# A change to a kernel

A Trainium2 kernel in Tile. Each change is traced through the code before it is run; then its result is given, and at the end why.

## The inputs

From the reference program:

~~~python
D_MODEL = 1024
BATCH = 1
SEQ = 1024
DEPTH = 1
GRID_W = 64
CTX_LEN = 256
N_HEADS = 8
N_KV_HEADS = 2
HEAD_DIM = 64
GQA_GROUP = N_HEADS // N_KV_HEADS
ATT_WIDTH = N_HEADS * HEAD_DIM
KV_WIDTH = N_KV_HEADS * HEAD_DIM
CONV_WIDTH = D_MODEL - ATT_WIDTH
CONV_GROUPS = 8
CONV_K = 3
WINDOW = 128
BLOCK = 128
ROPE_THETA = 10000.0
N_EXPERTS = 16
EC_CAPACITY_FACTOR = 2
D_EXPERT = 1024
EPS = 1e-6
IN_WIDTH = ATT_WIDTH + 2 * KV_WIDTH + 3 * CONV_WIDTH
SPLIT_POINTS = [ATT_WIDTH, ATT_WIDTH + KV_WIDTH, ATT_WIDTH + 2 * KV_WIDTH,
                ATT_WIDTH + 2 * KV_WIDTH + CONV_WIDTH, ATT_WIDTH + 2 * KV_WIDTH + 2 * CONV_WIDTH]
kernel_name = "hybrid_dit_swa_shortconv_ecmoe"
_drawn_inputs = setup_inputs
def setup_inputs(seed: int = 0) -> dict:
    key = jax.random.key(seed)
    ks = jax.random.split(key, 17)
    D = D_MODEL
    nrm = jax.random.normal
    f32 = jnp.float32
    return {
        "x": nrm(ks[0], (BATCH, SEQ, D), f32),
        "c": nrm(ks[1], (BATCH, D), f32),
        "ctx": nrm(ks[2], (BATCH, CTX_LEN, D), f32),
        "c_ctx": nrm(ks[3], (D,), f32),
        "w_ada": nrm(ks[4], (DEPTH, D, 6 * D), f32) * (0.5 * D ** -0.5),
        "b_ada": nrm(ks[5], (DEPTH, 6 * D), f32) * 0.01,
        "g_mix": 1.0 + 0.1 * nrm(ks[6], (DEPTH, D), f32),
        "w_in": nrm(ks[7], (DEPTH, D, IN_WIDTH), f32) * D ** -0.5,
        "conv_w": nrm(ks[8], (DEPTH, CONV_K, CONV_WIDTH), f32) * CONV_K ** -0.5,
        "sink": nrm(ks[9], (DEPTH, N_HEADS), f32),
        "w_out": nrm(ks[10], (DEPTH, D, D), f32) * D ** -0.5,
        "g_ffn": 1.0 + 0.1 * nrm(ks[11], (DEPTH, D), f32),
        "w_router": nrm(ks[12], (DEPTH, D, N_EXPERTS), f32) * D ** -0.5,
        "w_gate": nrm(ks[13], (DEPTH, N_EXPERTS, D, D_EXPERT), f32) * D ** -0.5,
        "w_up": nrm(ks[14], (DEPTH, N_EXPERTS, D, D_EXPERT), f32) * D ** -0.5,
        "w_down": nrm(ks[15], (DEPTH, N_EXPERTS, D_EXPERT, D), f32) * D_EXPERT ** -0.5,
        "g_final": 1.0 + 0.1 * nrm(ks[16], (D,), f32),
    }
def setup_inputs(seed=0):
    import zlib
    import numpy as np
    out = dict(_drawn_inputs(seed))
    spreads = {}
    factors = {'ctx': 3.72, 'b_ada': 4.745, 'sink': 8.0, 'g_ffn': 3.268}
    for name, (base, spread) in spreads.items():
        noise = np.random.default_rng([zlib.crc32(name.encode()), seed]).standard_normal(out[name].shape)
        drawn = base * np.exp(spread * noise) if base else spread * noise
        out[name] = __import__('jax').numpy.asarray(drawn.astype(out[name].dtype))
    for name, factor in factors.items():
        out[name] = (out[name] * factor).astype(out[name].dtype)
    return out
~~~

## The kernel

This version passes the check below. Parts that the changes do not touch are left out, as marked.

~~~python
import math
import numpy as np
import concourse.bass as bass
import concourse.tile as tile
from concourse import mybir
from concourse._compat import with_exitstack
F32 = mybir.dt.float32
F32R = mybir.dt.float32r
BF = mybir.dt.bfloat16
I32 = mybir.dt.int32
AF = mybir.ActivationFunctionType
OP = mybir.AluOpType
AX = mybir.AxisListType
ET = mybir.EngineType
D = 1024
# ... lines 16 to 19 left out
NE = 16
CAP = 128
EPS = 1e-6
NT = S // 128
KC = D // 128
# ... lines 25 to 29 left out
NADD = 6
class Slots:
# ... lines 32 to 36 left out
    def get(self, shape, dtype, name, slot=None):
        assert slot is not None or self.free_list, sorted(self.names.values())
        i = self.free_list.pop(0) if slot is None else slot
        self.count += 1
        self.names[i] = name
        t = self.pool.tile([128, 2048], dtype, tag=f"slot{i}", name=f"{name}_{self.count}")
        return shaped(t, shape), i
    def put(self, *slots):
        for s in slots:
            assert s not in self.free_list
            self.free_list.append(s)
            self.names.pop(s, None)
def shaped(t, shape):
    v = t[:, :math.prod(shape)]
    if len(shape) == 2:
        v = v.rearrange("p (a b) -> p a b", a=shape[0])
    elif len(shape) == 3:
        v = v.rearrange("p (a b c) -> p a b c", a=shape[0], b=shape[1])
    return v
def weave(streams):
    left = [[g, 0.0, total] for g, total in streams]
    while left:
        s = min(left, key=lambda q: q[1] / q[2])
        try:
            s[1] += next(s[0])
        except StopIteration:
            left.remove(s)
def steps(*gens):
    for g in gens:
        yield from g
@with_exitstack
def tile_layer(ctx, tc, x, c, cx, c_ctx, w_ada, b_ada, g_mix, w_in, conv_w, sink, w_out, g_ffn,
               w_router, w_gate, w_up, w_down, g_final, rope, amask, ident_in, triu_in, iota_in, out):
    nc = tc.nc
    consts = ctx.enter_context(tc.tile_pool(name="consts", bufs=1))
    big = ctx.enter_context(tc.tile_pool(name="big", bufs=1))
    work = ctx.enter_context(tc.tile_pool(name="work", bufs=1))
    psum = ctx.enter_context(tc.tile_pool(name="psum", bufs=1, space=bass.MemoryType.PSUM))
    dram = ctx.enter_context(tc.tile_pool(name="dram", bufs=1, space=bass.MemoryType.DRAM))
    ctx.enter_context(tc.manual_schedule(engines={ET.PE}))
    slots = Slots(big, NSLOT)
    x_t = x.rearrange("o (t p) d -> (o t) p d", p=128)
    cx_t = cx.rearrange("o (t p) d -> (o t) p d", p=128)
    out_t = out.rearrange("o (t p) d -> (o t) p d", p=128)
    wada_k = w_ada.rearrange("o (k p) f -> (o k) p f", p=128)
    win_v = w_in.rearrange("o (k p) f -> p (o k) f", p=128)
    wout_v = w_out.rearrange("o (k p) f -> p (o k) f", p=128)
# ... lines 84 to 90 stand in the diff
        return w4(name, shape, dtype, "wm")
    def p2(i, name):
        return psum.tile([128, 2, 512], F32, tag=f"P{i}", name=name)
    def p1(i, name):
        return psum.tile([128, 512], F32, tag=f"C{i}", name=name)
    flip = [0]
    def p1n(name, n=2):
        flip[0] = (flip[0] + 1) % n
        return p1(flip[0], name)
    mm = nc.tensor.matmul
    def load_pair(src, i, name):
        t, s = slots.get((2, D), F32, name)
        nc.sync.dma_start(t, src.rearrange("o (t p) d -> p (o t) d", p=128)[:, 2 * i:2 * i + 2, :])
        return t, s
    wa = []
    def wa_load(k):
        t, s = slots.get((2 * D,), F32, "wa")
        nc.sync.dma_start(t, wada_k[k][:, 0:2 * D])
        wa.append((t, s))
    wa_load(0)
    ident = consts.tile([128, 128], F32, name="ident")
    nc.sync.dma_start(ident, ident_in)
    small = consts.tile([128, 128], F32, name="small")
    nc.sync.dma_start(small[0:8], c.rearrange("o (k p) -> (o k) p", p=128))
    nc.sync.dma_start(small[8:16], c_ctx.rearrange("(k p) -> k p", p=128))
    nc.sync.dma_start(small[16:64], b_ada.rearrange("o (k p) -> (o k) p", p=128))
# ... lines 117 to 127 stand in the diff
    wkv_r, s_wkvr = slots.get((8, 256), F32, "wkvr")
    nc.sync.dma_start(wkv_r, win_v[:, :, QW:768])
    xp = [load_pair(x, i, "xt") for i in range(2)]
    ropet = work.tile([128, NT, 3, 32], F32, tag="early", name="ropet")
    nc.sync.dma_start(ropet, rope)
    ssq = consts.tile([128, 16], F32, name="ssq")
    rstd = consts.tile([128, 16], F32, name="rstd")
    mhalf = consts.tile([128, 1], F32, name="mhalf")
    nc.vector.memset(mhalf, -0.5)
    ntmp = consts.tile([128, 2, 16], F32, name="ntmp")
    ones_b = consts.tile([128, 128], BF, name="ones_b")
    nc.vector.memset(ones_b, 1.0)
    ones_f = consts.tile([128, 1], F32, name="ones_f")
    nc.vector.memset(ones_f, 1.0)
    smallT = consts.tile([128, 92], F32, name="smallT")
    ps = p1n("ps_small")
    nc.tensor.transpose(ps[:, :92], small[:92], ident[:92, :92])
    nc.vector.tensor_copy(smallT, ps[:, :92])
    badaT = smallT[:, 32:64]
    gmixT = smallT[:, 64:72]
    convT_w = smallT[:, 72:84]
    gffnT = smallT[:, 84:92]
    silu_c = consts.tile([128, 16], F32, name="silu_c")
    nc.scalar.activation(silu_c, smallT[:, 0:16], AF.Silu)
    cst = consts.tile([128, 8, 4], F32R, name="cst")
    for j in range(2):
        sl = silu_c[:, 8 * j:8 * j + 8]
# ... lines 155 to 159 left out
    def rsqrt(col):
        a, y = ntmp[:, 0, col:col + 1], rstd[:, col:col + 1]
        nc.gpsimd.tensor_scalar(a, ssq[:, col:col + 1], 1.0 / D, EPS, op0=OP.mult, op1=OP.add)
        nc.gpsimd.tensor_tensor(y, a, mhalf, op=OP.pow)
    def squares(tiles, c0):
        n = len(tiles)
        for i, t in enumerate(tiles):
            nc.scalar.activation(w4("junk"), t, AF.Square, accum_out=ssq[:, c0 + i:c0 + i + 1])
        a = ntmp[:, 0, c0:c0 + n]
        nc.gpsimd.tensor_scalar(a, ssq[:, c0:c0 + n], 1.0 / D, EPS, op0=OP.mult, op1=OP.add)
        nc.gpsimd.tensor_tensor(rstd[:, c0:c0 + n], a, mhalf.to_broadcast([128, n]), op=OP.pow)
    def normed(tiles, c0):
        for i, t in enumerate(tiles):
            nc.vector.tensor_scalar(t, t, rstd[:, c0 + i:c0 + i + 1], None, op0=OP.mult)
# ... lines 174 to 178 left out
    def split(name, src, shape):
        hi, s1 = slots.get(shape, F32R, name + "h")
        lo, s2 = slots.get(shape, F32R, name + "l")
        nc.scalar.copy(hi, src)
        nc.vector.tensor_tensor(lo, src, hi.bitcast(F32), op=OP.subtract)
        return hi, lo, s1, s2
    pm = [p2(0, "pm0"), p2(1, "pm1")]
    for k in range(KC):
        t, s = wa[k]
        hi, s1 = slots.get((2 * D,), F32R, "wah")
        lo, s2 = slots.get((2 * D,), F32R, "wal")
        parts = 1 if k < KC - 1 else 2
        for i in range(parts):
            cols = slice(i * 2 * D // parts, (i + 1) * 2 * D // parts)
            nc.scalar.copy(hi[:, cols], t[:, cols])
            nc.vector.tensor_tensor(lo[:, cols], t[:, cols], hi[:, cols].bitcast(F32), op=OP.subtract)
            for w, first, last in ((hi, k == 0, False), (lo, False, k == KC - 1)):
                for n in range(4 * i // parts, 4 * (i + 1) // parts):
                    mm(pm[n // 2][:4, n % 2, :], cst[:, k, :], w[:, n * 512:(n + 1) * 512], start=first, stop=last)
        slots.put(s, s1, s2)
    mrow = slots.get((4, 512), F32, "mrow")
    for n in range(4):
        (nc.scalar.copy if n % 2 else nc.vector.tensor_copy)(mrow[0][:4, n], pm[n // 2][:4, n % 2, :])
# ... lines 202 to 204 left out
    for j in range(16):
        nc.tensor.transpose(pmT[:, 4 * j:4 * j + 4], mflat[:4, j * 128:(j + 1) * 128], ident[:4, :4])
    slots.put(mrow[1])
    mparts = work.tile([128, 16, 2, 2], F32, tag="sa", name="mparts")
    nc.vector.tensor_copy(mparts.rearrange("p j a b -> p (j a b)"), pmT[:, :64])
    pmTv = work.tile([128, 16, 2], F32, tag="lgT", name="pmTv")
    nc.vector.tensor_tensor(pmTv, mparts[:, :, :, 0], mparts[:, :, :, 1], op=OP.add)
    mshift = consts.tile([128, 8, 2], F32, name="mshift")
    mscale = consts.tile([128, 8, 2], F32, name="mscale")
    for j in (1, 0):
        nc.vector.tensor_tensor(mshift[:, :, j], pmTv[:, 0:8, j], smallT[:, 16:24], op=OP.add)
        nc.vector.tensor_tensor(mscale[:, :, j], pmTv[:, 8:16, j], smallT[:, 24:32], op=OP.add)
        nc.vector.scalar_tensor_tensor(mscale[:, :, j], mscale[:, :, j], 1.0, gmixT, op0=OP.add, op1=OP.mult)
    normed(tiles_of([ctx_tiles]), 8)
    wkv_h, skv1 = slots.get((8, 256), F32R, "wkvh")
    wkv_l, skv2 = slots.get((8, 256), F32R, "wkvl")
    for i in range(2):
        ks = slice(4 * i, 4 * i + 4)
        nc.scalar.copy(wkv_h[:, ks], wkv_r[:, ks])
        nc.vector.tensor_tensor(wkv_l[:, ks], wkv_r[:, ks], wkv_h[:, ks].bitcast(F32), op=OP.subtract)
    slots.put(s_wkvr)
    xp += [load_pair(x, 2 + i, "xt") for i in range(2)]
    sinkb = consts.tile([128, NH], F32, name="sinkb")
    sink8 = consts.tile([128, NH], F32, name="sink8")
    nc.sync.dma_start(sinkb, sink.partition_broadcast(128).rearrange("p o h -> p (o h)"))
    nc.vector.tensor_scalar(sink8, sinkb, -1.0, None, op0=OP.mult)
    def hT_slots(n, name):
        return [slots.get((4, n), F32R, name + a) for a in ("h", "l", "h", "l")]
    def build_hT(tiles, j, hT, k, mem=None):
        n = 128 * len(tiles)
        ps = p1n("ps_xt", 3)
        for i, t in enumerate(tiles):
            nc.tensor.transpose(ps[:, i * 128:(i + 1) * 128], t[:, k * 128:(k + 1) * 128], ident)
# ... lines 238 to 247 stand in the diff
        return hT[2 * g][0][:, kk, tok], hT[2 * g + 1][0][:, kk, tok]
    kcv, s_kc = slots.get((1536,), F32R, "kcv")
    KCx = kcv[:, 0:1024].rearrange("p (a b c) -> p a b c", a=2, b=2)
    VCx = kcv[:, 1024:1536].rearrange("p (a b) -> p a b", a=2)
    vx, s_vx = slots.get((8, 256), F32R, "vx")
    KX, s_kx = zip(*[slots.get((2, S), F32R, "kx") for _ in range(2)])
    def proj_kv(hT, banks, k):
        for i in range(2 * len(banks)):
            hi, lo = hl(hT, k, slice(i * 128, (i + 1) * 128))
            ps = banks[i // 2][:, (i % 2) * 256:(i % 2) * 256 + 256]
            mm(ps, hi, wkv_h[:, k], start=k == 0 and i % 2 == 0, stop=False, skip_group_check=True)
            mm(ps, hi, wkv_l[:, k], start=False, stop=False, skip_group_check=True)
            mm(ps, lo, wkv_h[:, k], start=False, stop=k == KC - 1 and i % 2 == 1, skip_group_check=True)
    def rotary(v, t0, nt, n):
        t12 = w4("t12", (2, nt * n * HD))
        out1, t2 = t12[:, 0], t12[:, 1]
        for i in range(nt):
            m = slice(i * n * HD, (i + 1) * n * HD)
            tab = ropet[:, t0 + i:t0 + i + 1]
            nc.vector.tensor_tensor(out1[:, m].rearrange("p (h d) -> p h d", d=32), v[i].rearrange("p (h d) -> p h d", d=32),
                                    tab[:, :, 0].to_broadcast([128, 2 * n, 32]), op=OP.mult)
            nc.vector.tensor_tensor(t2[:, m].rearrange("p (h d) -> p h d", d=HD), v[i].rearrange("p (h d) -> p h d", d=HD),
                                    tab[:, 0, 1:3].rearrange("p a b -> p (a b)").unsqueeze(1).to_broadcast([128, n, HD]),
                                    op=OP.mult)
        o, t = [q.rearrange("p (h d) -> p h d", d=HD) for q in (out1, t2)]
        nc.vector.tensor_tensor(o[:, :, 0:32], o[:, :, 0:32], t[:, :, 32:64], op=OP.add)
        nc.vector.tensor_tensor(o[:, :, 32:64], o[:, :, 32:64], t[:, :, 0:32], op=OP.add)
        return out1
    def kv_post(bank, vdst, t0, kp):
        v2 = bank.rearrange("p (t c) -> p t c", t=2)
        for i in range(2):
            vin = v2[:, i, 128:256].rearrange("p (a c) -> p a c", a=2)
            vd = vdst[:, i].rearrange("p (a b c) -> p a b c", a=2, b=2)
            nc.scalar.copy(vd[:, :, 0], vin)
            nc.vector.tensor_tensor(vd[:, :, 1], vin, vd[:, :, 0].bitcast(F32), op=OP.subtract)
        if t0 is None:
# ... lines 284 to 288 left out
        hi, lo = [kp[:, a].rearrange("p a (b c) -> p a b c", b=2) for a in range(2)]
        nc.scalar.copy(hi, kin)
        nc.vector.tensor_tensor(lo, kin, hi.bitcast(F32), op=OP.subtract)
        return kp
    def kv_late(half):
        both, s_ = slots.get((2, D), F32R, "kp")
# ... lines 295 to 298 left out
        kps[half, "slot"] = s_
# ... lines 300 to 319 left out
    def wq_split(i):
        g, j = divmod(i, 2)
        if j == 0:
            wq.append([slots.get((4, 512), F32R, "wq" + a) for a in "hl"])
        hi, lo, src = [v[:, 2 * j:2 * j + 2] for v in (wq[g][0][0], wq[g][1][0], wqr[g][0])]
        nc.scalar.copy(hi, src)
        nc.vector.tensor_tensor(lo, src, hi.bitcast(F32), op=OP.subtract)
        if j == 1:
            slots.put(wqr[g][1])
    wqr, kps = [], {}
    def urgent(gen):
        while True:
            with tc.high_priority(offset=1000):
                c = next(gen, None)
            if c is None:
                return
            yield c
    def kv_stream():
        for i in range(3 * KC + LAG):
            n, k = divmod(i, KC)
            if i == 2 * KC:
                slots.put(xp[0][1], xp[1][1])
                hfs, s_hfs = slots.get((4, 512), F32, "hfs")
            if n < 3:
                build_hT(*feeds[n], k, hfs if n == 2 else None)
            m, k = divmod(i - LAG, KC)
            if m >= 0:
                proj_kv(feeds[m][2], banks[m], k)
            yield 1.74 if n else 0.9
            if i == 2:
                norm_tiles(xp[:2], 0)
            if i == 7:
                norm_tiles(xp[2:], 4)
            if i == KC + 1:
                slots.put(ctx_tiles[1])
            if i == KC + LAG:
                slots.put(*[s for _, s in hcT])
                kps["c"] = kv_post(banks[0][0], VCx, None, w4("kp", (2, 4, 128), F32R))
                hT.append(hT_slots(512, "hT"))
                feeds.append(([xp[2 + i // 2][0][:, i % 2] for i in range(4)], 0, hT[1]))
                for g in range(2):
                    r, s_ = slots.get((4, 512), F32, "wqr")
                    nc.sync.dma_start(r, win_v[:, 4 * g:4 * g + 4, 0:QW])
                    wqr.append((r, s_))
            if i == KC + LAG + 4:
                kv_turn(kps["c"], [KCx[:, a] for a in range(2)])
            if i == 2 * KC + 1:
                wq_split(0)
                wq_split(1)
            if i == 3 * KC:
                slots.put(xp[2][1], xp[3][1], s_hfs)
                wq_split(2)
                wq_split(3)
        slots.put(skv1, skv2)
        kv_late(1)
        kv_late(0)
# ... lines 376 to 433 stand in the diff
        half, i = divmod(t, 4)
        ps = p2(1, "ps_q")[:, 0] if t % 2 else p1(3, "ps_q")
        for k in range(KC):
            hi, lo = hl(hT[half], k, slice(i * 128, (i + 1) * 128))
            g, kk = divmod(k, 4)
            mm(ps, hi, wq[g][0][0][:, kk], start=k == 0, stop=False)
            mm(ps, hi, wq[g][1][0][:, kk], start=False, stop=False)
            mm(ps, lo, wq[g][0][0][:, kk], start=False, stop=k == KC - 1)
            yield 0.65
# ... lines 443 to 445 left out
        nc.scalar.activation(qs[:, :, 0, :], tv, AF.Copy, scale=-0.125)
        nc.vector.scalar_tensor_tensor(qs[:, :, 1, :], tv, -0.125, qs[:, :, 0, :].bitcast(F32), op0=OP.mult,
                                       op1=OP.subtract)
        qs_of[t] = qs
    def q_turn(t):
        if t % 2 == 0:
            qT.append(slots.get((2, 8, 128), F32R, "qT"))
        qs = qs_of.pop(t)
        for g in range(2):
            pq = p1n("pq", 3)
            for h in range(4):
                nc.tensor.transpose(pq[:, h * 128:(h + 1) * 128],
                                    qs[:, 4 * g + h].rearrange("p a b -> p (a b)").bitcast(F32), ident)
            nc.scalar.copy(qT[-1][0][:, t % 2, 4 * g:4 * g + 4].rearrange("p a b -> p (a b)"), pq)
    def q_stream():
        for t in range(NT):
            for i, c in enumerate(q_proj(t)):
                yield c
                if t and i == (5 if t == 1 else 5):
                    q_turn(t - 1)
                    yield 0.9
# ... lines 467 to 473 stand in the diff
    mx = consts.tile([128, NT, NH], F32, name="mx")
    esum = consts.tile([128, NT, NH], F32, name="esum")
    rec = consts.tile([128, NT, NH], F32, name="rec")
    prob = {}
    def geometry(b):
        blocks = [t for t in (b - 1, b, b + 1) if 0 <= t < NT]
        return blocks, 128 * (2 + len(blocks))
    def scores(u):
# ... lines 482 to 484 left out
        loc = slice(blocks[0] * 128, (blocks[-1] + 1) * 128)
        sm2, s_sm = slots.get((2, 640), F32, "sm")
        for i in range(2):
            h = 2 * hp + i
            ps = p2(0, "ps_s")
            st = qT[b // 2][0][:, b % 2, h]
            for a in range(2):
                mm(ps[:, 0, 256:512], st, KCx[:, a, kv, :], start=a == 0, stop=a == 1)
            for a in range(2):
                mm(ps[:, 1, 0:W - 256], st, KX[a][:, kv, loc], start=a == 0, stop=a == 1)
            sm = sm2[:, i, :W]
            src = ps.rearrange("p a b -> p (a b)")[:, 256:256 + W]
            dst = sm
            if b == 0:
                mk = maskt.rearrange("p (a b) -> p a b", a=2)[:, :, 0:256]
                dst, src = [v.rearrange("p (a b) -> p a b", a=2) for v in (sm, src)]
            else:
                mk = maskt[:, 0:W]
            nc.vector.tensor_tensor_reduce(dst, src, mk, op0=OP.add, op1=OP.min, scale=1.0,
                                           scalar=sink8[:, h:h + 1], accum_out=mx[:, b, h:h + 1])
            nc.scalar.activation(sm, sm, AF.Exp, bias=mx[:, b, h:h + 1], scale=-1.0,
# ... lines 506 to 508 left out
        hs = slice(2 * hp, 2 * hp + 2)
        r = rec[:, b, hs]
        nc.vector.tensor_tensor(r, sinkb[:, hs], mx[:, b, hs], op=OP.add)
        nc.scalar.activation(r, r, AF.Exp)
        nc.vector.tensor_tensor(r, r, esum[:, b, hs], op=OP.add)
        nc.vector.reciprocal(r, r)
        for i in range(2):
            share = rec[:, b, 2 * hp + i:2 * hp + i + 1]
            if i:
                nc.scalar.activation(sm2[:, i, :W], sm2[:, i, :W], AF.Copy, scale=share)
            else:
                nc.vector.tensor_scalar(sm2[:, i, :W], sm2[:, i, :W], share, None, op0=OP.mult)
        prob[u] = (sm2, s_sm)
    ptf = [0]
    def values(u):
        b, hp = divmod(u, 4)
        kv = hp // 2
# ... lines 526 to 532 stand in the diff
            for a in range(2):
                for n, j in enumerate(js):
                    vt = (VCx[:, j] if j < 2 else vx[:, blocks[j - 2]])[:, kv * 128:(kv + 1) * 128]
                    mm(po, vt, pth[:, a, n * 256:(n + 1) * 256], start=j == 0 and a == 0, stop=j == nb - 1 and a == 1)
        for j0 in range(0, nb, 2):
            js = list(range(j0, min(j0 + 2, nb)))
            n = 256 * len(js)
            ptf[0] ^= 1
            pt = p1(2 + ptf[0], "pt")
            for q, j in enumerate(js):
                for i in range(2):
                    nc.tensor.transpose(pt[:, (2 * q + i) * 128:(2 * q + i + 1) * 128],
                                        sm2[:, i, j * 128:(j + 1) * 128], ident)
            pth = w4("pth", (2, 512), F32R)
            nc.scalar.copy(pth[:, 0, :n], pt[:, :n])
            nc.vector.tensor_tensor(pth[:, 1, :n], pt[:, :n], pth[:, 0, :n].bitcast(F32), op=OP.subtract)
            pending.append((pth, js))
            if len(js) == 2:
                yield
        slots.put(s_sm)
        flush()
        yield
        while pending:
            flush()
        if b // 4 not in attT:
            attT[b // 4] = slots.get((4, 512), F32, "attT")
        up = work.tile([64, 2, 128], F32, tag="up", name="up")
        nc.scalar.copy(up.rearrange("p b c -> p (b c)"), po[64:128])
        pov = po.rearrange("p (b c) -> p b c", b=2)
        for par in range(2):
            dst = attT[b // 4][0][64 * par:64 * par + 64, hp, (b % 4) * 128:(b % 4 + 1) * 128]
            nc.vector.tensor_tensor(dst, pov[:64, par], up[:, par], op=OP.add)
        if b % 2 and hp == 3:
            slots.put(qT[b // 2][1])
    rt = {}
    def router_consts():
        triu = consts.tile([128, 128], BF, name="triu")
# ... lines 570 to 575 stand in the diff
        yield
        pbias = p1(3, "pbias")
        for k in range(KC):
            mm(pbias[:, :NE], b2T[:, k:k + 1].to_broadcast([128, 128]), wr[:, k, :], start=k == 0, stop=k == KC - 1)
        lbias = consts.tile([128, NE], F32, name="lbias")
# ... lines 581 to 593 stand in the diff
                next(g, None)
                if i < 5:
                    yield 1
                if u == 0 and g is sc:
                    yield 1
    cvT = {}
    conv_col = {0: CG0, 1: HV0, 2: BG0}
    conv_w_of = {}
    def conv_load(i):
# ... lines 603 to 605 left out
        raw = wm("wcr", (8, 128))
        c0 = conv_col[part] + f * 128
        nc.sync.dma_start(raw, win_v[:, :, c0:c0 + 128])
        wsp, s_w = slots.get((2, 8, 128), F32R, "wcs")
        nc.scalar.copy(wsp[:, 0], raw)
        nc.gpsimd.tensor_tensor(wsp[:, 1], raw, wsp[:, 0].bitcast(F32), op=OP.subtract)
        conv_w_of[i] = (wsp, s_w)
    def conv():
        st = {}
        conv_load(0)
        for i in range(12):
            f, part = divmod(i, 3)
            conv_load(i + 1)
            wsp, s_w = conv_w_of.pop(i)
            if part == 0:
                st["cg"] = wm("cg", (2, 512))
                st["u"] = wm("u", (S + 2,))
                nc.vector.memset(st["u"][:, 0:1], 0.0)
                nc.vector.memset(st["u"][:, S + 1:S + 2], 0.0)
            for half in range(2):
                ps = p1n("ps_cv")
                for k in range(KC):
                    hi, lo = hl(hT[half], k, slice(0, 512))
                    mm(ps, wsp[:, 0, k], hi, start=k == 0, stop=False)
                    mm(ps, wsp[:, 0, k], lo, start=False, stop=False)
                    mm(ps, wsp[:, 1, k], hi, start=False, stop=k == KC - 1)
                    yield 1
                tok = slice(half * 512, (half + 1) * 512)
                if part == 0:
                    nc.scalar.copy(st["cg"][:, half], ps)
                elif part == 1:
                    nc.vector.tensor_tensor(st["u"][:, 1 + half * 512:1 + (half + 1) * 512], ps, st["cg"][:, half],
                                            op=OP.mult)
                else:
                    if f == 2 and half == 0:
                        cvT[1] = slots.get((2, S), F32, "cvT")
                    dst = st["y"] if f == 0 else cvT[f // 2][0][:, f % 2]
                    nc.vector.tensor_tensor(dst[:, tok], ps, st["y"][:, tok], op=OP.mult)
            slots.put(s_w)
            if i == 2:
                while len(slots.free_list) < 2:
                    yield 1
                cvT[0] = slots.get((2, S), F32, "cvT")
                nc.gpsimd.tensor_copy(cvT[0][0][:, 0], st["y"])
            if part == 1:
                y = st["cg"].rearrange("p a b -> p (a b)")
                u = st["u"]
                nc.gpsimd.tensor_scalar(y, u[:, 0:S], convT_w[:, f:f + 1], None, op0=OP.mult)
                tap = wm("tap", (S,))
                for j in (1, 2):
                    w = convT_w[:, 4 * j + f:4 * j + f + 1]
                    nc.scalar.activation(tap, u[:, j:j + S], AF.Copy, scale=w)
                    nc.gpsimd.tensor_tensor(y, y, tap, op=OP.add)
                st["y"] = y
    def bcast_row(dst, src):
        nc.sync.dma_start(dst, src.partition_broadcast(128))
# ... lines 662 to 664 left out
    def wo_load(i):
        g, n = divmod(i, 2)
        cols = slice(n * 512, (n + 1) * 512)
        r, s_r = slots.get((4, 512), F32, "wor")
        nc.sync.dma_start(r, wout_v[:, 4 * g:4 * g + 4, cols])
        nc.vector.tensor_tensor(r, r, crow["gt1"][:, None, cols].to_broadcast([128, 4, 512]), op=OP.mult)
        wo[g, n] = [r, s_r]
    def wo_split(i):
        r, s_r = wo[divmod(i, 2)]
        wo[divmod(i, 2)] = split("wo", r, (4, 512))
        slots.put(s_r)
    def attended(t, parts):
        half, i = divmod(t, 4)
        if t not in ah_of:
            ah_of[t] = slots.get((2, 8, 128), F32R, "ah")
        ah = ah_of[t][0]
        for k0, n in parts:
            if k0 == 0:
                src = attT[half][0][:, :, i * 128:(i + 1) * 128]
            else:
                src = cvT[(k0 - 4) // 2][0][:, k0 % 2:k0 % 2 + n, t * 128:(t + 1) * 128]
            nc.scalar.copy(ah[:, 0, k0:k0 + n], src)
            nc.vector.tensor_tensor(ah[:, 1, k0:k0 + n], src, ah[:, 0, k0:k0 + n].bitcast(F32), op=OP.subtract)
    def prepare():
        slots.put(s_kc, s_vx, *s_kx)
        crow["a"], crow["sa"] = slots.get((2, D), F32, "rowsA")
        crow["gt1"] = crow["a"][:, 0]
        bcast_row(crow["gt1"], rows_d[0])
        wo_load(0)
        yield 4
        wo_split(0)
        attended(0, ((0, 4),))
        wo_load(1)
        yield 8
        wo_split(1)
        attended(0, ((4, 2),))
# ... lines 701 to 707 stand in the diff
    slots.put(*[s for _, s in hT[1]])
    wo_load(3)
    wo_split(2)
    attended(0, ((6, 2),))
    wo_split(3)
    rowsb, s_rows1 = crow["a"], crow["sa"]
    rowsc, s_rows2 = slots.get((2, D), F32, "rowsB")
# ... lines 715 to 725 stand in the diff
    affh = consts.tile([128, 2, 2, 32], F32, name="affh")
    nc.gpsimd.memset(affh, 0.0)
    aff = consts.tile([128, NT, 32], F32, name="aff")
    nc.vector.memset(aff, 0.0)
    vals = work.tile([128, NT, NE, 8], BF, tag="early", name="vals")
    nc.vector.memset(vals, 0.0)
    res = consts.tile([128, NE], F32, name="res")
    srt = {}
    L = consts.tile([NE, 2, 128], F32, name="L")
# ... lines 735 to 737 left out
    def project(t):
        if t not in ah_of:
            attended(t, ((0, 4), (4, 2), (6, 2)))
        ah, s_ah = ah_of.pop(t)
# ... lines 742 to 744 left out
        h2_of[t] = wm("h2")
        po = p2(t % 2, "po")
        po = [po[:, 0], po[:, 1]]
        def chunk(k, ns):
            hi, lo = ah[:, 0, k], ah[:, 1, k]
            for a, j, first, last in ((hi, 0, k == 0, False), (hi, 1, False, False), (lo, 0, False, k == KC - 1)):
                for n in ns:
                    mm(po[n], a, wo[k // 4, n][j][:, k % 4], start=first, stop=last)
                yield len(ns) * 0.216
        def residual(n):
            cols = slice(n * 512, (n + 1) * 512)
            nc.vector.tensor_tensor(xt[:, cols], po[n], xt[:, cols], op=OP.add)
        def gained(cols):
            nc.vector.tensor_tensor(h2_of[t][:, cols], xt[:, cols], S2[:, cols], op=OP.mult)
        if t < NT - 1:
            for k in range(KC):
                yield from chunk(k, (0, 1))
            slots.put(s_ah)
# ... lines 763 to 766 left out
            if t >= NADD:
                gained(slice(0, D))
        else:
            pump(0)
            for k in range(KC):
                yield from chunk(k, (0,))
                if k % 4 == 3:
                    slots.put(*wo[k // 4, 0][2:])
# ... lines 775 to 778 left out
            gained(slice(0, 512))
            po2 = [po[1], p2(0, "po")[:, 0]]
            for c in range(2):
                cols = slice(512 + 256 * c, 768 + 256 * c)
                for k in range(KC):
                    hi, lo = ah[:, 0, k], ah[:, 1, k]
# ... lines 785 to 931 left out
    def after(load, ins):
        tc.add_manual_dep(load.ins, ins.ins.name,
                          mybir.DependencyInfo(mybir.DependencyClass.Sync, mybir.DependencyReason.DATA), reason="order")
    def pump(keep, most=99):
        got = []
        while todo and len(slots.free_list) > keep and len(got) < most and (todo[0][:2] != ("d", NE - 1) or todo[0][2] < 2 or NE - 2 in issued):
            m, e, kk = todo.pop(0)
            t, s = slots.get((2, D), F32, "raw")
            ld = (nc.sync.dma_start(t, wsrc[m][0, e, kk * 256:(kk + 1) * 256, :].rearrange("(k p) f -> p k f", p=128)))
            if gates.get((m, e, kk)):
                after(ld, gates[m, e, kk])
            got.append(ld)
# ... lines 944 to 961 left out
    def split_rows(m, e, k, parts=(0, 1)):
        t, s = loaded[m, e, k // 2]
        if 0 in parts:
            pair = wpairs.pop(0)
            whl[m, e, k] = slots.get((2, D), F32R, "whl", slot=pair)
        w, pair = whl[m, e, k]
        if 0 in parts:
            nc.scalar.copy(w[:, 0], t[:, k % 2])
# ... lines 970 to 972 left out
        if k % 2:
            if (m, e, k) == ("g", 0, 1):
                xslots.append(s)
            else:
                slots.put(s)
# ... lines 978 to 981 left out
    def beside(t, others):
        clock = 0.0
        for pe in project(t):
            clock += pe
            for other in others:
                while other[0] <= clock:
                    wait = next(other[1], None)
                    other[0] = clock + wait if wait is not None else 1e9
# ... lines 990 to 1007 stand in the diff
            slots.put(attT[0][1])
            slots.free_list.insert(0, slots.free_list.pop())
            pump(2)
    wpairs, xslots, whl = [], [], {}
    def pre_split(ks):
        for k in ks:
            split_rows("g", 0, k, (0,))
    attended(NT - 1, ((0, 4), (4, 2), (6, 2)))
    order_of = tc.manual_schedule(engines={ET.PE, ET.SP, ET.Activation, ET.Pool})
    with order_of:
        slots.put(attT[1][1], cvT[0][1], cvT[1][1])
        nsp = 2
        wpairs += [slots.free_list.pop(0) for _ in range(nsp)]
        beside(NT - 1, [[0.0, before(NT - 1)], [6.5, once(turn_last)], [7.4, once(logits_last)], [9.1, once(turn_third)], [10.0, once(logits_third)], [9.0, once(store_h2, NT - 2)],
                        [3.2, once(pre_split, (0,))], [8.0, once(keep_values, NT - 2)], [8.5, once(pre_split, (1,))]])
        slots.put(*wo[0, 1][2:], *wo[1, 1][2:], s_rows1)
        wpairs += [slots.free_list.pop(0) for _ in range(4 - nsp)]
        GT2 = w4("GT2")
        bcast_row(GT2, rows_d[3])
        with tc.high_priority():
            for _ in steps(route(NT - 1), sort(NT - 1, 1), merges((NT - 1,))):
                pass
        finish_h2(NT - 1)
        slots.put(s_rows2)
        xslots.append(slots.free_list.pop(0))
# ... lines 1033 to 1038 left out
    thr = consts.tile([NE, 1], F32, name="thr")
    nc.vector.tensor_reduce(thr, L[:, lcur[0]], axis=AX.X, op=OP.min)
    pth_ = p1(0, "pthr")
    nc.tensor.transpose(pth_[:, :NE], thr.to_broadcast([NE, 128]), ident[:NE, :NE])
    M = consts.tile([128, NT, 2, NE], BF, name="M")
    pos = work.tile([128, NT, 2, NE], F32, tag="mp", name="pos")
    def place(es):
# ... lines 1046 to 1050 left out
        pf = p1(1, "pf")[:, :NT * 2 * n].rearrange("p (t a e) -> p t a e", t=NT, a=2)
        mm(pf, triu, m, start=True, stop=False)
        for t in range(NT - 1):
            mm(pf[:, t + 1:], ones_b, m[:, t:t + 1].to_broadcast([128, NT - 1 - t, 2, n]), start=False, stop=False)
        above = work.tile([128, NE], BF, tag="got", bufs=2, name="above")[:, :n]
        with nc.allow_low_precision("small counts"):
            nc.vector.tensor_reduce(above, m[:, :, 0].rearrange("p t e -> p e t"), axis=AX.X, op=OP.add)
        mm(pf[:, :, 1], ones_b, above.unsqueeze(1).to_broadcast([128, NT, n]), start=False, stop=True)
        nc.vector.tensor_tensor(pos[:, :, :, es], pf, m, op=OP.mult)
        nc.vector.tensor_tensor(pos[:, :, 0, es], pos[:, :, 0, es], pos[:, :, 1, es], op=OP.add)
    idx = consts.tile([128, NE], I32, name="idx")
    gate_w = consts.tile([128, NE], F32, name="gate_w")
# ... lines 1063 to 1083 left out
    def transpose_split(src, name):
        s = xslots.pop(0)
        dst, _ = slots.get((2, 8, 128), F32R, name, slot=s)
# ... lines 1087 to 1108 left out
    def gather(e):
        xr = wm("xr")
        nc.gpsimd.indirect_dma_start(out=xr, out_offset=None, in_=h2_d[:, :],
                                     in_offset=bass.IndirectOffsetOnAxis(ap=idx[:, e:e + 1], axis=0))
# ... lines 1113 to 1135 left out
    def weighted(e, py):
        y = w4("yt")
        for n in range(2):
            cols = slice(n * 512, (n + 1) * 512)
# ... lines 1140 to 1142 left out
    def down_part(e):
        hTt, s_h = st.pop(e)["hT"]
        py = [p1(2 + n, "py") for n in range(2)]
        yield from expert_mm("d", e, hTt, py)
        xslots.append(s_h)
        if e < NE - 1:
            y = weighted(e, py)
            with tc.manual_schedule(engines={ET.Pool}):
                nc.gpsimd.indirect_dma_start(out=acc_d[:, :],
                                             out_offset=bass.IndirectOffsetOnAxis(ap=idx[:, e:e + 1], axis=0),
# ... lines 1153 to 1161 left out
        for i, _ in enumerate(gen):
# ... lines 1163 to 1184 left out
    last = NE - 1
# ... lines 1186 to 1207 left out
    nc.gpsimd.indirect_dma_start(out=xl, out_offset=None, in_=acc_d[:, :], in_offset=at_last)
# ... lines 1209 to 1228 left out
        py = [p1(2 + n, "py") for n in range(2)]
# ... lines 1230 to 1259 left out
    nc.gpsimd.indirect_dma_start(out=out.rearrange("o t d -> (o t) d"), out_offset=at_last, in_=y, in_offset=None)
def _constants():
# ... lines 1262 to 1275 left out
    ident = np.eye(128, dtype=np.float32)
    triu = np.triu(np.ones((128, 128))).astype(ml_dtypes.bfloat16)
# ... lines 1278 to 1283 left out
def kernel(**inputs):
# ... lines 1285 to 1291 left out
    for name, a in given:
        arrays[f"in_{name}_dram"] = a
        args.append(nc.dram_tensor(f"in_{name}_dram", a.shape, _mybir.dt.from_np(a.dtype), kind="ExternalInput").ap())
    for i, (shape, dtype) in enumerate(_OUTS):
        dt = _mybir.dt.from_np(np.dtype(dtype))
        args.append(nc.dram_tensor(f"out_{i}_dram", shape, dt, kind="ExternalOutput").ap())
# ... lines 1298 to 1302 left out
~~~

## The check

Each version is built for the chip and then run in the instruction-level simulator with its race detector on. The run must end, and the outputs must be finite and agree with the reference within bounds. A version can fail by a data race, a semaphore race, a deadlock, NaN or inf, wrong values, a read of memory that it has not written, or a refusal by the build. The simulator fills memory that was never written with NaN and refuses most reads of bytes that still belong to an earlier tile. Tile gives a tile its slot at its first write; tiles of one tag take their slots in the order in which the code first writes them, while other ready work may be reordered; a deadlock over slots is found when the kernel is built. The race detector takes semaphore waits and drains, with what follows from them, as order. Queue order serves between TensorE's matmuls and transposes, except in the row-tile case below; on another engine it does not order a compute instruction's write after an earlier compute instruction's read, whatever the distance. It also counts as data races, when nothing orders them, two engines on one PSUM bank and 32-partition quadrant, reads included; two matmuls from different row tiles of one tiling mode into one bank and quadrant; and two Pool instructions in which different Q7 cores both read or both write the same 16 partitions, the cores being counted from each operand's start partition. A wait on an engine's compute instruction covers its earlier compute instructions. Most reads of SBUF or PSUM bytes last written under another tensor's name are refused, padding included.

## Change 1, to the kernel above

~~~diff
--- before.py
+++ after.py
@@ -84,7 +84,6 @@
     rows_d = dram.tile([4, D], F32, name="rows_d")
     h2_d = dram.tile([S, D], F32, name="h2_d")
     acc_d = dram.tile([S, D], F32, name="acc_d")
-    msum_d = [dram.tile([128, D], F32, name=f"msum{r}_d") for r in range(4)]
     def w4(name, shape=(1024,), dtype=F32, tag="w4"):
         return shaped(work.tile([128, 1026 if dtype != BF else 2052], dtype, tag=tag, bufs=NW4, name=name), shape)
     def wm(name, shape=(1024,), dtype=F32):
@@ -117,11 +116,6 @@
     nc.sync.dma_start(small[64:72], g_mix.rearrange("o (k p) -> (o k) p", p=128))
     nc.sync.dma_start(small[72:84], conv_w.rearrange("o t (f p) -> (o t f) p", p=128))
     nc.sync.dma_start(small[84:92], g_ffn.rearrange("o (k p) -> (o k) p", p=128))
-    tokid = consts.tile([128, 1], F32, name="tokid")
-    nc.sync.dma_start(tokid, iota_in[:, 128:129])
-    tokrow = consts.tile([128, NT], I32, name="tokrow")
-    for t in range(NADD):
-        nc.vector.tensor_scalar(tokrow[:, t:t + 1], tokid, float(128 * t), None, op0=OP.add)
     for k in range(1, KC):
         wa_load(k)
     ctx_tiles = load_pair(cx, 0, "cxt")
@@ -238,10 +232,7 @@
         hf = mem[:, k % 4] if mem is not None else w4("hf", (n,), tag=("w4", "wm")[k % 2])
         hi, lo = hT[2 * (k // 4)][0][:, k % 4], hT[2 * (k // 4) + 1][0][:, k % 4]
         nc.scalar.activation(hf, ps[:, :n], AF.Identity, scale=mscale[:, k, j:j + 1], bias=mshift[:, k, j:j + 1])
-        if k % 2:
-            nc.vector.tensor_copy(hi, hf)
-        else:
-            nc.scalar.copy(hi, hf)
+        nc.scalar.copy(hi, hf)
         nc.vector.tensor_tensor(lo, hf, hi.bitcast(F32), op=OP.subtract)
     def hl(hT, k, tok):
         g, kk = divmod(k, 4)
@@ -376,58 +367,75 @@
     maskt = work.tile([128, 768], BF, tag="mp", name="maskt")
     nc.sync.dma_start(maskt, amask)
     modv = consts.tile([128, 32], F32, name="modv")
-    def mod_part(r, k, wt):
-        nc.sync.dma_start(wt, wada_k[k][:, (2 + r) * D:(3 + r) * D])
-        nc.scalar.activation(wt, wt, AF.Copy, scale=silu_c[:, k:k + 1])
+    def mod_add(src, k, acc, out=None):
         if k == 0:
-            nc.sync.dma_start(msum_d[r][:, :], wt)
+            nc.vector.tensor_scalar(acc, src, silu_c[:, 0:1], None, op0=OP.mult)
         else:
-            nc.gpsimd.indirect_dma_start(out=msum_d[r][:, :],
-                                         out_offset=bass.IndirectOffsetOnAxis(ap=tokrow[:, 0:1], axis=0),
-                                         in_=wt, in_offset=None, compute_op=OP.add)
-    def mod_stream():
-        yield 4
-        mem = []
-        for k in range(KC):
-            if k in (3, 5):
-                mem.append(slots.get((2, D), F32, "acc"))
-            if k == KC - 1:
-                slots.put(mem.pop(0)[1])
-            for r in range(3):
-                n = len(mem)
-                i = (3 * k + r) % (2 * n + 1)
-                mod_part(r, k, wm("wmod") if i == 2 * n else mem[i // 2][0][:, i % 2])
-                yield 1
-        slots.put(*[s_ for _, s_ in mem])
-    def mod_row(r):
-        wt = wm("wmod")
-        nc.sync.dma_start(wt, msum_d[r][:, :])
-        yield
-        yield
-        pr = p1(2, "prow")
-        for q in range(KC):
-            mm(pr[:, q:q + 1], wt[:, q * 128:(q + 1) * 128], ones_f, start=True, stop=True)
-        v = modv[:, 8 * r:8 * r + 8]
-        nc.vector.tensor_tensor(v, pr[:, 0:8], badaT[:, 8 * r:8 * r + 8], op=OP.add)
+            nc.vector.scalar_tensor_tensor(acc if out is None else out, src, silu_c[:, k:k + 1], acc, op0=OP.mult,
+                                           op1=OP.add)
+    def mod_sums(pr, acc, r, k0=0):
+        n = acc.shape[1] // 128
+        for q in range(n):
+            mm(pr[:, q:q + 1], acc[:, q * 128:(q + 1) * 128], ones_f, start=True, stop=True)
+        c = 8 * r + k0
+        v = modv[:, c:c + n]
+        nc.vector.tensor_tensor(v, pr[:, 0:n], badaT[:, c:c + n], op=OP.add)
         if r == 2:
-            nc.vector.scalar_tensor_tensor(v, v, 1.0, gffnT, op0=OP.add, op1=OP.mult)
-        yield
-        pr = p1(3, "prow")
-        nc.tensor.transpose(pr[:8, :128], v, ident)
+            nc.vector.scalar_tensor_tensor(v, v, 1.0, gffnT[:, k0:k0 + n], op0=OP.add, op1=OP.mult)
+    def mod_row(pr, r):
+        nc.tensor.transpose(pr[:8, :128], modv[:, 8 * r:8 * r + 8], ident)
         row = w4("prow", (128,))
         nc.scalar.copy(row[:8], pr[:8, :128])
         nc.sync.dma_start(rows_d[r].rearrange("(k p) -> k p", p=128), row[:8])
-        yield
-    def mod_late():
-        yield
-        yield
-        for k in range(KC):
-            mod_part(3, k, wm("wmod"))
-            yield
-        for r in (0, 1, 2):
-            yield from mod_row(r)
-        yield from router_consts()
-        yield from mod_row(3)
+    def mod_load(dst, r, k, cols):
+        nc.sync.dma_start(dst, wada_k[k][:, (2 + r) * D + cols.start:(2 + r) * D + cols.stop])
+    def mod_stream():
+        yield 9
+        acc, s_acc = slots.get((2, D), F32, "acc")
+        items = [(k, r) for k in range(KC) for r in (1, 2)]
+        st_, mem = {}, []
+        for i in range(len(items) + 2):
+            if i == 8:
+                mem.append(slots.get((2, D), F32, "acc"))
+            if i < len(items):
+                k, r = items[i]
+                st_[i] = wm("wmod") if not mem or i % 3 == 2 else mem[0][0][:, i % 3]
+                mod_load(st_[i], r, k, slice(0, D))
+            if i > 1:
+                k, r = items[i - 2]
+                mod_add(st_.pop(i - 2), k, acc[:, r - 1])
+            yield 1
+        slots.put(mem[0][1])
+        yield 1
+        pr = p2(0, "prow")
+        for r in (1, 2):
+            mod_sums(pr[:, r - 1], acc[:, r - 1], r)
+        slots.put(s_acc)
+        for r in (1, 2):
+            mod_row(pr[:, r - 1], r)
+    def mod_attention(accp):
+        stage = work.tile([128, 2, 384], F32, tag="early", name="stage")
+        cols = (slice(0, 384), slice(384, 768), slice(768, 1024))
+        items = [(n, k) for n in range(3) for k in range(KC)]
+        def load(i):
+            if i < len(items):
+                n, k = items[i]
+                w = cols[n].stop - cols[n].start
+                mod_load(stage[:, i % 2, :w], 0, k, cols[n])
+        load(0)
+        load(1)
+        yield 4
+        for i, (n, k) in enumerate(items):
+            w = cols[n].stop - cols[n].start
+            src = stage[:, i % 2, :w]
+            last = k == KC - 1
+            mod_add(src, k, accp[:, :w], src if last else None)
+            if last:
+                yield 1
+                mod_sums(accp, src, 0, cols[n].start // 128)
+            load(i + 2)
+            yield 1
+        mod_row(p1(3, "prow"), 0)
     qT = []
     qs_of = {}
     def q_proj(t):
@@ -467,7 +475,7 @@
                 if t == 1 and i in (3, 7):
                     turn_later(i == 3)
                     yield 1.8
-    weave([(urgent(steps(kv_stream(), q_stream())), 95.0), (mod_stream(), 28.0)])
+    weave([(urgent(steps(kv_stream(), q_stream())), 95.0), (mod_stream(), 29.0)])
     for r in wq:
         slots.put(r[0][1], r[1][1])
     attT = {}
@@ -526,7 +534,7 @@
         blocks, W = geometry(b)
         nb = W // 128
         sm2, s_sm = prob.pop(u)
-        po = p2(1, "po_att")[:, 0, 0:256]
+        po = pb[:, 0, 0:256]
         pending = []
         def flush():
             pth, js = pending.pop(0)
@@ -570,6 +578,8 @@
         nc.sync.dma_start(triu, triu_in)
         iota1 = consts.tile([128, 128], F32, name="iota1")
         nc.sync.dma_start(iota1, iota_in[:, 0:128])
+        tokid = consts.tile([128, 1], F32, name="tokid")
+        nc.sync.dma_start(tokid, iota_in[:, 128:129])
         wr = consts.tile([128, 8, NE], F32, name="wr")
         nc.sync.dma_start(wr, w_router.rearrange("o (k p) e -> p (o k) e", p=128))
         b2T, s2T = modv[:, 8:16], modv[:, 16:24]
@@ -581,13 +591,14 @@
         nc.vector.tensor_copy(lbias, pbias[:, :NE])
         nc.vector.tensor_tensor(wr, wr, s2T.unsqueeze(2).to_broadcast([128, KC, NE]), op=OP.mult)
         yield
-        rt.update(triu=triu, iota1=iota1, wr=wr, lbias=lbias)
+        rt.update(triu=triu, iota1=iota1, tokid=tokid, wr=wr, lbias=lbias)
     def attention():
-        late = mod_late()
+        rc = router_consts()
         for u in range(4 * NT + 1):
             if u == 2:
                 q_turn(NT - 1)
-            next(late, None)
+            if 20 <= u < 24:
+                next(rc, None)
             sc = scores(u) if u < 4 * NT else iter(())
             va = values(u - 1) if u else iter(())
             for i, g in enumerate((sc, va, sc, va, va, va)):
@@ -701,7 +712,8 @@
         yield 6
         wo_load(2)
         yield 4
-    weave([(steps(attention(), prepare()), 160.0), (conv(), 161.0)])
+    pb = p2(1, "po_att")
+    weave([(steps(attention(), prepare()), 160.0), (conv(), 161.0), (mod_attention(pb[:, 1]), 45.0)])
     late = [slots.free_list.pop(0) for _ in range(len(slots.free_list))]
     slots.put(*[s for _, s in hT[0]])
     slots.free_list += late
@@ -715,11 +727,13 @@
     GT1, S2, B2 = rowsb[:, 0], rowsb[:, 1], rowsc[:, 0]
     bcast_row(B2, rows_d[1])
     bcast_row(S2, rows_d[2])
-    triu, iota1, wr, lbias = [rt[k] for k in ('triu', 'iota1', 'wr', 'lbias')]
+    triu, iota1, tokid, wr, lbias = [rt[k] for k in ('triu', 'iota1', 'tokid', 'wr', 'lbias')]
     wmem = work.tile([128, 384], F32, tag="mp", name="wmem")
     fold, sign = wmem[:, 0:64], wmem[:, 64:65]
     nc.vector.tensor_tensor(fold, ident[:, 0:64], ident[:, 64:128], op=OP.add)
+    tokrow = consts.tile([128, NT], I32, name="tokrow")
     for t in range(NADD):
+        nc.vector.tensor_scalar(tokrow[:, t:t + 1], tokid, float(128 * t), None, op0=OP.add)
         nc.sync.dma_start(h2_d[t * 128:(t + 1) * 128, :], B2)
     for i in range(4):
         nc.vector.memset(sign[32 * i:32 * i + 32], 1.0 if i % 2 else -1.0)
@@ -990,18 +1004,47 @@
         for other in others:
             for _ in other[1]:
                 pass
+    def last_row():
+        mem, s_ = slots.get((4, 512), F32, "gt2")
+        items = [(n, k) for n in range(2) for k in range(KC)]
+        def load(i):
+            if i < len(items):
+                n, k = items[i]
+                mod_load(mem[:, 1 + i % 3], 3, k, slice(n * 512, n * 512 + 512))
+        for i in range(3):
+            load(i)
+        yield 8
+        for i, (n, k) in enumerate(items):
+            mod_add(mem[:, 1 + i % 3], k, mem[:, 0])
+            load(i + 3)
+            if k == KC - 1:
+                yield 3
+                mod_sums(p1(1, "prow"), mem[:, 0], 3, 4 * n)
+            yield 4
+        mod_row(p1(1, "prow"), 3)
+        slots.put(s_)
+        while True:
+            yield 99
+    lrow = last_row()
     def before(t):
         side = [route(t - 1)] if t else []
         if t in batches:
             t0, n = batches[t]
             side += [sort(t0, n), merges(range(t0, t0 + n))]
         return steps(*side)
+    def last_row_part():
+        c = 0.0
+        while c < 18:
+            w = next(lrow)
+            c += w
+            yield w
     def once(f, *args):
         f(*args)
         return
         yield
     for t in range(NT - 1):
-        beside(t, [[0.0, before(t)]])
+        lr = [[0.0, last_row_part()]] if 1 <= t < 5 else []
+        beside(t, [[0.0, before(t)]] + lr)
         if t:
             keep_values(t - 1)
         if t == 4:
~~~

### Trace

1. The hunks, in order.
 - `msum_d` and the early `tokid`/`tokrow` go. The DRAM accumulation of modulation rows disappears.
 - `build_hT` always makes `hi` on ScalarE.
 - `mod_part`, the old `mod_row` and `mod_late` become `mod_add`, `mod_sums`, a new `mod_row`, `mod_load`, `mod_stream` (rows 1, 2; slots "acc", tag wm, bank pair P0) and `mod_attention` (row 0; tag "early", second bank of P1, then C3).
 - The first weave's total goes from 28 to 29.
 - `values` uses `pb[:, 0, 0:256]`; `pb` is one P1 tile for the whole second weave, which gains a third stream of total 45.
 - `tokid` moves into `router_consts`, run at u = 20..23; `tokrow` moves after the weave.
 - `last_row` makes row 3 with one slot and C1, in portions during t = 1..4.

2. Removed names. Is `msum_d` or an early `tokrow` still read? The printed readers of `msum_d` are the deleted functions. `tokid` comes back through `rt.update(... tokid=tokid ...)`. `router_consts` yields twice, so it needs three calls of `next(rc, None)` and gets four. It reads `modv[:, 8:16]` and `modv[:, 16:24]`, which `mod_stream` writes in the first weave. Closed.

3. `mod_stream`, run by hand. It yields 9, then 18 times 1, then 1. For i = 0, 1 it loads (k=0, r=1) and (0, 2). At i = 2 it loads (1, 1) and adds item 0 by `tensor_scalar`. At i = 17 it adds item 15, that is (7, 2). Each row gets eight terms, with `silu_c[:, 0:8]` being c. `acc[:, r - 1]` has 1024 columns, so `mod_sums` writes 8 columns.
 Could P0 be held by an unfinished `kv_stream` bank? The PE work comes after 28 of 29, that is about 91.7 of 95 in the urgent stream. `kv_stream` costs 7.2 plus 1.74 for each of 16 + LAG steps, so for a LAG below 8 it is over by about 49 and `kv_late` has been traced. The definition of `banks` is left out, but its readers precede this point.

4. Slots in the first weave. "acc" is taken at 9/29, near 29.5 of the urgent stream (kv step about 21), earlier than before. `NSLOT` is left out. Counting held slots there: `kcv`, `vx`, two `kx`, eight `hT`, two `wkv`, two `xp`, `hfs`, two `wq` and one `wqr` give 20, and "acc" makes 21. Step 2*KC + 1 already reached 21 for a moment before its `put`. That fits. The later peak depends on LAG, which is not printed, so it stays open.

5. `mod_attention` arithmetic. Columns are 384, 384 and 256, giving 3 + 3 + 2 matmuls, with `k0` = 0, 3, 6. VectorE operands are `src` in SBUF and `acc` in PSUM, one tensor input from PSUM, with fp32 output: legal. At k = 7 the result goes to `src` in SBUF, so PE can take it as stationary. The matmuls then overwrite `accp`, whose last read was that same VectorE instruction; Tile tracks this. `start=True` clears bits of its own 2 KiB bank only, as the Trainium skill's page on PSUM states, so `po` in the other bank keeps its bits. Tag "early" needs 2 × 384 × 4 = 3072 bytes, equal to `ropet`'s 8 × 3 × 32 × 4.

6. Is row 0 written before `prepare` reads it? `mod_attention` yields 4 + 24 + 3 = 31, so its end comes at 31/45 = 0.69. `attention` yields 5 for each of 33 u plus 2, that is 167, so `prepare` starts at 167/160 = 1.04. `mod_row(p1(3, "prow"), 0)` is therefore traced before `bcast_row(crow["gt1"], rows_d[0])`. On C3, `pt` and `pbias` are each written and read with no yield between, so nothing holds that bank across the PE order.

7. One `pb` for all units: is the matmul into `po` ordered after the earlier reads `nc.scalar.copy(up..., po[64:128])` and the `tensor_tensor` on `pov[:64, par]`? They touch one tile, and Tile emits write-after-read waits from its accesses. `pb` is assigned before the weave starts, so the closure has it.

8. `last_row`, run by hand. Who writes `rows_d[3]` before `bcast_row(GT2, rows_d[3])`? Only `mod_row(p1(1, "prow"), 3)`, which follows the item loop. Yields: 8; items 0–6 give 4 each; item 7 gives 3, 4; items 8–14 give 4 each; item 15 gives 3, 4; only the next resume runs `mod_row`. The sum before it is 8 + 64 + 6 = 78.
 `last_row_part` runs `while c < 18`:
 - t = 1: 8, 12, 16, 20, stop after item 2.
 - t = 2: items 3–6 reach 16, item 7's 3 makes 19, stop.
 - t = 3: resume makes the sums, 4; items 8–11 make 20, stop.
 - t = 4: items 12–14 make 12, item 15's 3 makes 15; resume, sums, 4 makes 19, stop.
 The portions take 20 + 19 + 20 + 19 = 78. The generator is left suspended at item 15's final `yield 4`.

9. Does anything resume it? `beside` drains `other[1]`, which is the `last_row_part` generator; that ends at its own `while`, not `lrow`'s. The guard is `1 <= t < 5`, so t = 5, 6 give an empty `lr`. The `beside(NT - 1, ...)` list names no part of it. `lrow` is a new name, so unchanged left-out lines cannot advance it. `mod_row(..., 3)` and `slots.put(s_)` are never traced.

10. Consequence. `rows_d` is a DRAM tile whose rows 0, 1, 2 are written; row 3 has no writer. `bcast_row(GT2, rows_d[3])` still loads it to all 128 partitions, and those bytes were never written. The old kernel wrote the row in `mod_late`, which is gone. The un-returned slot also leaves `slots.free_list` one shorter; whether a later `get` or `pop(0)` then runs dry depends on left-out lines.

11. Other places. C1 in `mod_sums` may meet tiles of `route` or `sort`, whose lines are left out; not decided. `tokrow` is written by VectorE before its later uses, with the same operands as before.

12. Weighing. The missing write of row 3 is certain on every schedule, since the portions consume exactly 78 and the write needs one more resume. The slot leak and the unseen C1 users are only possible. The forecast is a read of never-written memory at the `GT2` broadcast; if the simulator lets that load through, its NaN fill would be the next symptom.

Verdict before the run: it reads memory that it has not written, or goes out of bounds (chance of passing: 4 in 100).

### Result

The version produced NaN or inf.

~~~text
NonfiniteError: rows_d_71 has 131072 nan elements, 100%
~~~

## Trying a fix

Steps 8 to 10 found it: portions ending at `c < 18` leave `lrow` suspended before `mod_row(..., 3)`. The 131072 NaNs are 128 x 1024, the `GT2` broadcast of `rows_d[3]`. A bound of 20 finishes the row and returns its slot before the `pump(2)` of t = 4.

~~~diff
--- before.py
+++ after.py
@@ -1035,5 +1035,5 @@
     def last_row_part():
         c = 0.0
-        while c < 18:
+        while c < 20:
             w = next(lrow)
             c += w
~~~

With 20, t = 1 ends after item 2, t = 2 reaches 23 after item 7 and its sums, t = 3 ends after item 12, and t = 4 runs items 13 to 15, the sums and `mod_row`, then meets `yield 99`. Both sums and `mod_row` fall in the drain after `before(t)`, which favours C1. The returned slot lets one more load start. A fault hidden behind the NaN remains the main risk. Chance of passing: 85 in 100.

The patched version passed the check.

The run confirms that row 3 is finished once `lrow` gets its last resume; no chip ran the patched version. It cures the fault: the row is computed and its slot returned, with no added wait and the change kept. It gives up the smaller portion at t = 2, now 23 instead of 19. That the sums and `mod_row` fall in the drain assumes that left-out lines 763 to 766 add no yield. The benefit for C1 and the one extra load also rest on left-out lines.

## Why change 1 failed

The deciding rule comes from the code: a generator's tail runs only when something resumes it, and the draining loop in `beside` resumes `lrow` only through `last_row_part`, whose `while` ends before the resume that `mod_row(..., 3)` needs. Before the change, `attention` called `next(late, None)` 33 times and `mod_late` yields 28 times, so its `mod_row(3)` always completed.

A chip would be harmed too (not run): by the code, `GT2` would take whatever DRAM held.

The trace in hindsight. The cause was reached: steps 8 and 9 decided it, and the message reports it as the "next symptom" that step 12 named. The recounts of 31/45, 167/160, 3072 bytes and, for a small LAG, 21 slots agree with the printed code.

Step 4's later slot peak, the slot leak in step 10 and C1 in step 11 rested on left-out lines. The result shows that the build finished and the run began despite the leak; the patched version returns the slot. It leaves the "acc" timing as it was, so the slot peak closes for the check. It still uses C1, but a portion bound of 20 moves the first `mod_sums` from t = 3 to t = 2 and `mod_row` into t = 4, so the C1 doubt closes for the patched version only.

To carry over. When work moves into a generator advanced in budgeted portions, add up the yields against the portions and check that the code after the last counted yield, here a DRAM row's only write, is resumed before its reader is issued.
